# A change to a kernel

A Trainium2 kernel in raw Bass. Each change is traced through the code before it is run; then its result is given, and at the end why.

## The inputs

From the reference program:

~~~python
D_MODEL = 1024
BATCH = 1
SEQ = 512
DEPTH = 2
N_A_LAYERS = DEPTH // 2
N_B_LAYERS = DEPTH - N_A_LAYERS
D_FF = 4 * D_MODEL
NORM_EPS = 1e-6
CHUNK = 128
SGU_WIDTH = D_MODEL
SGU_GROUPS = 8
SGU_GROUP_DIM = SGU_WIDTH // SGU_GROUPS
N_HEADS = 16
N_KV_HEADS = 4
HEADS_PER_GROUP = N_HEADS // N_KV_HEADS
HEAD_DIM = D_MODEL // N_HEADS
CMP_BLOCK = 32
CMP_STRIDE = 16
CMP_HIDDEN = 4 * HEAD_DIM
SEL_BLOCK = 64
N_SELECT = 16
WINDOW = 512
Q_BLOCK = 16
N_BRANCH = 3
FORCE_SCORE = 1e4
DEPTH_2 = 1
D_MIX = D_MODEL
SB_HEADS = 8
SB_HEAD_DIM = 64
SB_WIDTH = SB_HEADS * SB_HEAD_DIM
DF_HEADS = 4
DF_HEAD_DIM = 64
DF_V_DIM = 2 * DF_HEAD_DIM
DF_QK_WIDTH = DF_HEADS * 2 * DF_HEAD_DIM
DF_WIDTH = DF_HEADS * DF_V_DIM
IN_COLS = 4 * SB_WIDTH + 2 * DF_QK_WIDTH + 2 * DF_WIDTH
BLOCK_Q = 128
EPS = 1e-6
_drawn_inputs = setup_inputs
def setup_inputs(seed=0):
    out = dict(first_inputs(seed))
    for name, value in second_inputs(seed + 1).items():
        if name != "x":
            out[name + "_2"] = value
    return out
def setup_inputs(seed=0):
    import zlib
    import numpy as np
    out = dict(_drawn_inputs(seed))
    spreads = {}
    factors = {'a_ln_b': 3.959,
     'cmp_b1': 6.476,
     'cmp_b2': 3.415,
     'norm_g_2': 8.0,
     'b_ada_2': 8.0,
     'q_norm_g_2': 8.0,
     'k_norm_g_2': 8.0,
     'lambda_q1_2': 4.761,
     'lambda_k1_2': 8.0,
     'lambda_q2_2': 64.0,
     'lambda_k2_2': 64.0,
     'subln_g_2': 36.606}
    for name, (base, spread) in spreads.items():
        noise = np.random.default_rng([zlib.crc32(name.encode()), seed]).standard_normal(out[name].shape)
        drawn = base * np.exp(spread * noise) if base else spread * noise
        out[name] = __import__('jax').numpy.asarray(drawn.astype(out[name].dtype))
    for name, factor in factors.items():
        out[name] = (out[name] * factor).astype(out[name].dtype)
    return out
~~~

## The kernel

This version passes the check below. Parts that the changes do not touch are left out, as marked.

~~~python
import math
import numpy as np
import concourse.bass as bass
from concourse import mybir
F32 = mybir.dt.float32
F32R = mybir.dt.float32r
BF16 = mybir.dt.bfloat16
ALU = mybir.AluOpType
ACT = mybir.ActivationFunctionType
AX_X = mybir.AxisListType.X
RADD = bass.bass_isa.ReduceOp.add
P = 128
T, D = 512, 1024
# ... lines 14 to 20 left out
HEADS, GROUPS, HD = 16, 4, 64
CMP, CMP_STRIDE, CMP_BLOCK = 31, 16, 32
LAM_INIT = 0.8 - 0.6 * math.exp(-0.3 * 0)
# ... lines 24 to 26 left out
Q_POS, Q_B2, Q_QG, Q_KG, Q_SUB, PAR2 = 0, 32, 33, 34, 35, 36
# ... lines 28 to 47 left out
SV_CHUNK, SG_CHUNK, DF_CHUNK, OUT_CHUNK = 48, 49, 50, 54
# ... lines 49 to 52 left out
def program(nc, x, c, ada_w, ada_b, norm_g, a_w_in, a_ln_g, a_ln_b, a_w_s, a_b_s, a_w_out, kv_ada_w,
# ... lines 54 to 57 left out
    def at(name, shape, dt, offset):
        return nc.alloc_sbuf_tensor_at(name, shape, dt, offset=offset)
# ... lines 60 to 63 left out
    X, _ = sb("X", [P, TT, D])
# ... lines 65 to 71 left out
    WH, o_w = sb("WH", [P, 4, 2048], F32R)
    MRAW, o_mraw = sb("MRAW", [P, 2, 4, 512])
    MACC, o_macc = sb("MACC", [P, 512])
    MROW, _ = sb("MROW", [P, 512])
    GB, _ = sb("GB", [P, 2, 512])
    GATE, o_gate = sb("GATE", [P, 3, D])
    RB, o_rb = sb("RB", [P, 2, 512])
    SQ, _ = sb("SQ", [P, 2, 512])
    sb("RK_END", [P, 32])
    IDENT, _ = sb("IDENT", [P, P])
    C1, _ = sb("C1", [P, PAR1])
    C02, _ = sb("C02", [P, P + PAR2])
    MCOL, _ = sb("MCOL", [P, P])
    AB, _ = sb("AB", [P, 2, 8])
    AB2, _ = sb("AB2", [P, 2, 8])
    SCT, _ = sb("SCT", [P, 2, 8])
    CS, _ = sb("CS", [P, 8])
    ST, _ = sb("ST", [P, 3, 8])
    EPST, _ = sb("EPST", [P, 1])
    GT, o_gt = sb("GT", [P, TT, GROUPS * 4 * 3])
    SM, _ = sb("SM", [P, 48])
    NS, _ = sb("NS", [P, 2, TT])
    ONES, _ = sb("ONES", [P, 1])
# ... lines 95 to 99 left out
    M3 = [at("M3a", [P, 4, 512], F32, o_w + 24576), at("M3b", [P, 4, 512], F32, o_y + 8192)]
# ... lines 101 to 114 left out
    VT = at("VT", [P, 2, TT, GROUPS * HD], F32, o_macc)
    RK = at("RK", [P, 2, 8, 130], F32, o_rb)
    CW1 = [at("CW1k", [P, 16, 256], F32, o_mraw), at("CW1v", [P, 16, 256], F32, o_hid)]
    w_at = [o_w]
    def scratch(name, shape, dt=F32):
        t = at(name, shape, dt, w_at[0])
        w_at[0] += -(-int(np.prod(shape[1:])) * 4 // 32) * 32
        assert w_at[0] <= o_w + 32768
# ... lines 123 to 126 left out
    W2K, W2V = scratch("W2K", [P, 2, 2, HD]), scratch("W2V", [P, 2, HD])
    B2V = scratch("B2V", [CMP, HD])
    KC = scratch("KC", [P, GROUPS, 2, 32], F32R)
    KCh, KCl = KC[:, :, 0, :], KC[:, :, 1, :]
    VC = scratch("VC", [P, GROUPS, 2 * HD])
    MD, IDB = scratch("MD", [P, P], BF16), scratch("IDB", [P, P], BF16)
    MCM = scratch("MCM", [P, TT, 32], BF16)
    assert w_at[0] <= o_w + 16384
    w_at[0] = o_w + 16384
# ... lines 136 to 139 left out
        ("SQT", o_hid), ("SKT", o_hid + 8192), ("SV", o_hid + 16384), ("SG", o_hid + 24576),
        ("DQ", o_y), ("DK", o_y + 8192), ("DG", o_mraw), ("DV", o_mraw + 8192))]
    SQT, SKT, SV, SG, DQ, DK, DG, DV = second
    SBH, SBL = at("SBH", [P, 4, T], F32R, o_hid), at("SBL", [P, 4, T], F32R, o_hid + 8192)
# ... lines 144 to 150 stand in the diff
    LOWER, LOWER_L = (at(n, [P, 768], dt, o_macc + 2048) for n, dt in (("LOWER", F32), ("LOWER_L", F32R)))
    LOWER_H = at("LOWER_H", [P, 640], F32R, o_macc + 5120)
    TRI, NON = (at(n, [P, P], F32R, o_rb + 2048 + 512 * i) for i, n in enumerate(("TRI", "NON")))
    MS, IDS = (at(n, [P, P], BF16, o_rb + 3072 + 256 * i) for i, n in enumerate(("MS", "IDS")))
# ... lines 155 to 165 left out
    def sem(name):
        return nc.alloc_semaphore(name)
    par1_in, par_in, ws_in, ln_in, bs_in = (sem(n) for n in ("par1_in", "par_in", "ws_in", "ln_in", "bs_in"))
    x_in = [sem(f"x_in{tt}") for tt in range(TT)]
    pool_c, ones_c = sem("pool_consts"), sem("ones")
    w_in = [sem(f"w_in{s}") for s in range(4)]
    w_hi, w_lo, w_used = sem("w_hi"), sem("w_lo"), sem("w_used")
    m_in = [sem("m_in0"), sem("m_in1")]
    m3_in, w_first, w_hi0 = [sem("m3_in0"), sem("m3_in1")], sem("w_first"), sem("w_hi_first_half")
    m_acc, m_red, m_c, m_post, gb_in = (sem(n) for n in ("m_acc", "m_red", "m_c", "m_post", "gb_in"))
    full, ev_a, ev_d = sem("full"), sem("ev_a"), sem("ev_d")
    tile_hi, tile_rdy = sem("tile_hi"), sem("tile_rdy")
    cols, act_c, coef = sem("cols"), sem("act_c"), sem("coef")
    n_sq, n_sd, n_rs, n_y, n_x, n_xn, n_full = (sem(n) for n in (
        "n_sq", "n_sd", "n_rs", "n_y", "n_x", "n_xn", "n_full"))
    coef0, x_raw, x_ev = sem("first_coefs"), sem("x_raw"), sem("x_scaled")
    mix_t, mix_w, mix_b, mix_e, mix_cr = (sem("mix_" + n) for n in (
        "turned", "weights", "bias", "bias_moved", "bias_ready"))
    relu_rdy, relu_sq = sem("relu_rdy"), sem("relu_sq")
    n_s1, n_bi, n_g1, n_ev, n_e2, t2_hi, t2_rdy = (sem(n) for n in (
        "n_first_sum", "n_first_bias", "n_first_gated", "n_turned", "n_turned2", "tile2_hi", "tile2_rdy"))
    ln_st, ln_sd, ln_v, mix_c = sem("ln_st"), sem("ln_sd"), sem("ln_v"), sem("mix_c")
    cw0_in, cw1_in = sem("cw0_in"), [sem("cw1_in0"), sem("cw1_in1")]
    cw_in, hc_f, hc_b, hc_r, kc_f, kc_r = (sem(n) for n in (
        "cw_in", "hc_full", "hc_bias", "hc_rdy", "kc_full", "kc_rdy"))
    k_hi, k_lo, kc_full32 = sem("k_hi"), sem("k_lo"), sem("kc_full32")
    vc_zero, vc_copies = sem("nsa_cmp_values_cleared"), sem("nsa_cmp_values_copied")
    a_sh, a_st, a_sc, a_mx, a_nm, a_ex, a_cs, a_rc = (sem("nsa_" + n) for n in (
# ... lines 194 to 201 stand in the diff
        "lam_in", "lam", "sq", "ss", "sd", "r", "n"))
    d_sl, d_sa, d_sb, d_sc, d_nm, d_ex, d_rc, d_nr, d_t, d_pt, d_pv, d_o = (sem("d_" + n) for n in (
        "slope", "staged_a", "staged_b", "scores", "negmax", "exp", "recip", "diff", "turned", "pt", "pv", "out"))
    d_sq, d_ss, d_sd, d_rs, d_on, d_ot, d_f = (sem("d_o_" + n) for n in (
        "sq", "ss", "sd", "rs", "on", "turned", "gated"))
    pool_passed, sync_passed = sem("pool_passed"), sem("sync_passed")
    out_rdy, out_done = sem("out_rdy"), sem("out_done")
    def cols_of(w, at_, n=512):
        return w.rearrange("(k p) n -> p k n", p=P)[:, :, bass.ds(at_, n)]
# ... lines 211 to 220 left out
    FF_MODS = (((), ((0, 0),), ((1, 0), (2, 0)), ((3, 0),), ((0, 1),), ((1, 1),), ((2, 1), (4, 0)), ((3, 1), (0, 2)),
                ((1, 2),), ((2, 2),), ((4, 1), (3, 2)), ((0, 3), (1, 3)), ((2, 3),), ((3, 3),), (), ()),
               ((), ((0, 0),), ((1, 0),), (), ((0, 1),), (), ((1, 1),), (), ((0, 2),), (), ((0, 3),), (), (), (), (), ()))
# ... lines 224 to 229 stand in the diff
        n = Count()
        def half_weight(w, col, u):
            src = w.rearrange("(k p) n -> p k n", p=P)[:, bass.ds(4 * (u % 2), 4), bass.ds(col, 512)]
# ... lines 233 to 246 left out
        def mod(which, chunk, gate=None):
# ... lines 248 to 267 left out
        def rows(dst, at_, src):
            k = src.shape[0]
            sp.dma_start(dst[at_:at_ + k, :], src).then_inc(par1_in if dst is PR1 else par_in, 16)
# ... lines 271 to 285 left out
        for half in range(2):
            s = slice(HD * half, HD * half + HD)
# ... lines 288 to 290 left out
        rows(PR2, Q_SUB, subln_g_2)
# ... lines 292 to 361 left out
        sp.dma_start(B2V[:], cmp_b2[1:2, :].to_broadcast([CMP, HD])).then_inc(cw_in, 16)
# ... lines 363 to 370 left out
        for i, v in enumerate((lambda_q1_2, lambda_q2_2, lambda_k1_2, lambda_k2_2)):
            sp.dma_start(LAM[:, i, :], v.to_broadcast([P, HD])).then_inc(lam_in, 16)
# ... lines 373 to 382 left out
    def pool_program(pool):
# ... lines 384 to 404 left out
        pool.tensor_tensor(flat(MIXC[:]), flat(MIXC[:]), flat(BS[:]), ALU.add).then_inc(mix_cr, 1)
# ... lines 406 to 425 left out
        def stage_hi(pair, e):
            s, q = slice(HD * e, HD * e + HD), 2 * (pair % 2) + e
# ... lines 428 to 431 left out
        def stage_lo(pair, e):
            s, o, q = slice(HD * e, HD * e + HD), slice(HD * (1 - e), HD * (1 - e) + HD), 2 * (pair % 2) + e
            pool.wait_ge(a_sh, 2 * pair + 2)
            pool.tensor_tensor(QS[o, q, :], QT[s, pair, :], QS[s, q, :].bitcast(F32), ALU.subtract).then_inc(a_st, 1)
            pool.wait_ge(a_st, 2 * pair + e + 1)
        def weights(u):
# ... lines 438 to 440 left out
            for at_, br_ in parts(u):
                w, c_ = PB[row(u) % 12][:, at_:at_ + L], 12 + 12 * (S % 2) + 6 * blk + 3 * e + 1 + br_
                pool.tensor_scalar(w, w, SM[:, c_:c_ + 1], None, ALU.mult).then_inc(a_ps, 1)
# ... lines 444 to 451 left out
        pool.tensor_copy(VC[32:64, :, HD:2 * HD], VC[0:32, :, 0:HD]).then_inc(vc_copies, 1)
        pool.wait_ge(vc_copies, 1)
        for S in range(SUPER):
# ... lines 455 to 487 left out
        pool.tensor_copy(MB[:], MBF[:]).then_inc(pool_c, 1)
        pool.memset(BONE[:], 0.0).then_inc(pool_c, 1)
        pool.wait_ge(pool_c, 26)
# ... lines 491 to 496 stand in the diff
            s = slice(HD * e, HD * e + HD)
            o = slice(HD * (1 - e), HD * (1 - e) + HD)
            if h >= 2:
                pool.wait_ge(z_z, 2 * h - 2)
            pool.tensor_copy(ZK[o, 0, :], SKT[s, j, :]).then_inc(z_sk, 1)
# ... lines 502 to 507 stand in the diff
                s, c_ = slice(HD * e, HD * e + HD), slice(256 * half, 256 * half + 256)
                pool.tensor_copy(FQ[s, e, c_], DQ[s, head, c_]).then_inc(staged, 1)
                pool.wait_ge(staged, 3 * head + 1 + e)
            pool.tensor_scalar(SID[:, half, :], IDENT[:], SLP[:, head:head + 1], None, ALU.mult
                               ).then_inc(staged, 1)
            pool.wait_ge(staged, 3 * head + 3)
        pool.wait_ge(z_r, 3 * SB_HEADS)
        pool.memset(FQ[:], 0.0).then_inc(pool_c, 1)
        pool.wait_ge(pool_c, 29)
# ... lines 517 to 522 stand in the diff
                pool.wait_ge(d_sc, 8 * h - 4 + 4 * half)
                stage_df(half, h)
    SUPER, PER = 2 * KT, 7
    UNITS = PER * SUPER
    TURN_LAG, COPY_LAG, VALUES_LAG = 12, 14, 16
    def unit(u):
        S, i = u // PER, u % PER
# ... lines 530 to 536 left out
        S, i, pair, qts, blk, br, e, L = unit(u)
        return ((0, 0), (L, 1)) if br is None else ((0, br),)
    def wide(u):
        S, i, pair, qts, blk, br, e, L = unit(u)
# ... lines 541 to 548 left out
        S, i = u // PER, u % PER
# ... lines 550 to 562 left out
    SB_BANK, SB_COL, SB_AT = (0, 1, 0, 2), (0, 0, P, 0), (0, 512, P, 768)
    SB_PART = ((0, 768, 0), (768, 1280, 1024))
# ... lines 565 to 567 left out
    def act_program(act):
# ... lines 569 to 593 left out
        def scaled(k, src, done):
            if k >= 2:
                act.wait_ge(tile_rdy, k - 1)
            act.activation(RB[:, k % 2, :], src, ACT.Identity, scale=AB[:, 0, k:k + 1],
# ... lines 598 to 742 left out
        def ff(second):
            def relu2(first_k):
                def evict(b, ps):
# ... lines 746 to 749 left out
                    act.activation(RB[:, k % 2, :], ps, ACT.Relu).then_inc(relu_rdy, 1)
                    act.wait_ge(relu_rdy, r + 1)
                    act.activation(HIDh[:, k, :], RB[:, k % 2, :], ACT.Square).then_inc(tile_hi, 1)
# ... lines 753 to 801 left out
        for j in range(2):
            for mo in range(2):
                act.wait_ge(hc_b, 4 * j + 2 * mo + 2)
                act.activation(HC[:, mo, :].rearrange("p (g c) -> p g c", c=CMP),
                               hidden(j, mo)[:, 1:129].rearrange("p (g c) -> p g c", c=32)[:, :, 0:CMP],
                               ACT.Gelu_apprx_tanh, bias=SM[:, 40 + 2 * j + mo:41 + 2 * j + mo]).then_inc(hc_r, 1)
            if j == 0:
                act.wait_ge(kc_f, 1)
                act.wait_ge(pool_c, 8)
                act.activation(KCF[:, :, 0:CMP], PS[:, 3, 0:GROUPS * CMP].rearrange("p (g c) -> p g c", c=CMP),
                               ACT.Identity,
                               bias=C02[:, P + Q_B2:P + Q_B2 + 1]).then_inc(kc_full32, 1)
        def exp(u):
            S, i, pair, qts, blk, br, e, L = unit(u)
            act.wait_ge(a_nm, u + 1)
            if i == 0:
                act.activation(PBC[S % 2][:], PBC[S % 2][:], ACT.Exp, scale=-1.0).then_inc(a_ex, 1)
# ... lines 819 to 822 left out
            for j, (at_, br_) in enumerate(parts(u)):
                c_ = 2 * (u % 4) + j
                a = act.activation(w[:, at_:at_ + L], PS[:, u % 3, at_:at_ + L], ACT.Exp, bias=SM[:, c_:c_ + 1],
                                   accum_out=SM[:, sums + br_:sums + br_ + 1])
            a.then_inc(a_ex, 1)
        def copy(u):
# ... lines 829 to 831 left out
            p = P if u % PER else HD
# ... lines 833 to 841 left out
        for t in range(UNITS + VALUES_LAG + 1):
# ... lines 843 to 846 left out
            S, at_ = (t - VALUES_LAG - PER) // PER, (t - VALUES_LAG) % PER
            if at_ == 0 and 0 <= S < SUPER:
# ... lines 849 to 860 left out
        def hi_two(u):
            if u % 2 == 0:
                act.wait_ge(w_used, u // 2)
            else:
                act.wait_ge(full, 4 * CHUNK_GROUP[(u - 3) // 2] + 4)
            hi(u)
        hi_two(2 * SG_CHUNK)
        chunk(to(lambda b: SV[:, b, :]), split=False)
        hi_two(2 * SG_CHUNK + 1)
        def sb_exp(h, part):
            f, t, _ = SB_PART[part]
            act.wait_ge(z_az, 2 * h + part + 1)
            act.activation(AZ[h % 2][:, f:t], AZ[h % 2][:, f:t], ACT.Exp).then_inc(z_e, 1)
        def sb_log(h, part):
            f, t, _ = SB_PART[part]
            act.wait_ge(z_e, 2 * h + part + 1)
            act.activation(AZ[h % 2][:, f:t], AZ[h % 2][:, f:t], ACT.Ln, bias=1.0).then_inc(z_l, 1)
        def sb_weights(h, i):
            b, f, t = ((1, 512, 768), (0, 0, 512), (2, 768, 1280))[i]
            act.wait_ge(z_r, 3 * h + i + 1)
            act.activation(AZ[h % 2][:, f:t], PS[:, 3 * (h % 2) + b, 0:t - f], ACT.Exp).then_inc(z_a, 1)
        def softplus_hi(h, part):
            f, t, _ = SB_PART[part]
            act.wait_ge(z_sp, 2 * h + part + 1)
            act.activation(SPH[h % 2][:, f:t], AZ[h % 2][:, f:t], ACT.Copy).then_inc(z_sh, 1)
        def lower_hi(h):
            act.wait_ge(z_c, 3 * h + 3)
            act.activation(LOWER_H[:], LOWER[:, 0:640], ACT.Copy).then_inc(z_ch, 1)
# ... lines 889 to 906 left out
                act.activation(DV[:, b, :], PS[:, 7, :], ACT.Copy).then_inc(ev_a, 1)
        def norm_root(i):
            act.wait_ge(dn_ss, i + 1)
# ... lines 910 to 917 stand in the diff
        for part in range(2):
            softplus_hi(0, part)
        gate_raw(1)
        lower_hi(0)
# ... lines 922 to 924 left out
        hi_two(2 * DF_CHUNK)
        gate_unit(3)
        hi_two(2 * DF_CHUNK + 1)
        n.group += 1
        for h in range(SB_HEADS):
            for i in range(3):
                sb_weights(h, i)
            if h < SB_HEADS - 1:
# ... lines 933 to 937 left out
            if h < SB_HEADS - 1:
                for part in range(2):
                    softplus_hi(h + 1, part)
            if h < SB_HEADS - 1:
                lower_hi(h + 1)
            for i in ((h,), (6, 7), ())[max(h - 5, 0)]:
                norm_root(i)
# ... lines 945 to 954 stand in the diff
        def df_exps(n_):
            for u in (2 * n_, 2 * n_ + 1):
                d = u % 6
# ... lines 958 to 961 left out
                act.activation(DB[d][:, 0:L], PS[:, u % 4, 0:L], ACT.Exp, bias=SM[:, u % 4:u % 4 + 1],
                               accum_out=SM[:, 4 + u % 4:5 + u % 4]).then_inc(d_ex, 1)
# ... lines 964 to 970 left out
        df_exps(1)
        for n_ in range(DF_STEPS + 1):
            if n_ + 2 < DF_STEPS:
# ... lines 974 to 979 stand in the diff
        act.wait_ge(d_ss, 4)
        act.activation(SM[:, 24:40], SM[:, 8:24], ACT.Sqrt, scale=1.0 / P, bias=EPST[:]).then_inc(d_sd, 1)
        for h in range(DF_HEADS):
# ... lines 983 to 987 left out
    def evict_raw(copy, done, b, ps):
        j = b // 2
        for e in range(2):
            h = 2 * (b % 2) + e
            two = ps[HD * e:HD * e + HD, :].rearrange("p (c m o) -> p o m c", m=8, o=2)
            for odd in range(2):
                last = copy(RK[HD * odd:HD * odd + HD, j, :, 1 + 32 * h:33 + 32 * h], two[:, odd])
# ... lines 995 to 997 left out
    PSF = PS[:].rearrange("p b n -> p (b n)")
    def column_of(m, count=1):
        at_ = 4 * (m == 8)
        return bank({6: 6, 7: 8, 8: 8, 9: 10}[m], 3)[:, at_:at_ + 4 * count]
    def dve_program(dve):
# ... lines 1003 to 1006 left out
        def lo(u, at_=None):
            dve.wait_ge(w_hi, at_ or u + 1)
            dve.tensor_tensor(WL[:, u % 4, 0:width(u)], RAW[:, u % 4, 0:width(u)],
                              WH[:, wslot(u), 0:width(u)].bitcast(F32), ALU.subtract).then_inc(w_lo, 1)
        def lo_half(u, i):
            s = slice(1024 * i, 1024 * i + 1024)
            dve.wait_ge(*((w_hi0, 1) if u == i == 0 else (w_hi, u + 1)))
            last = dve.tensor_tensor(WL[:, u % 4, s], RAW[:, u % 4, s], WH[:, u % 4, s].bitcast(F32), ALU.subtract)
# ... lines 1015 to 1017 left out
        def split_next():
            lo(2 * n.chunk + 2)
            lo(2 * n.chunk + 3)
        def mod_acc(vec, acc=MACC[:], after=None, part=range(KT), raw=None, m=None):
# ... lines 1022 to 1026 left out
            for k in part:
# ... lines 1028 to 1032 left out
                if k == 0:
                    dve.tensor_scalar(acc, src, vec[:, 0:1], None, ALU.mult).then_inc(m_acc, 1)
                else:
                    dve.wait_ge(m_acc, 8 * m + k)
                    dve.scalar_tensor_tensor(out=acc, in0=src, scalar=vec[:, k:k + 1], in1=acc,
                                             op0=ALU.mult, op1=ALU.add).then_inc(m_acc, 1)
        def mod_post(dst, gate=False):
            m = n.mod
            dve.wait_ge(m_red, m + 1)
            if gate:
                dve.wait_ge(gb_in, 32 * (n.gate + 1))
                dve.tensor_tensor(GB[:, 0, :], GB[:, 0, :], MROW[:], ALU.add).then_inc(m_c, 1)
# ... lines 1045 to 1047 left out
                else:
                    dve.tensor_tensor(dst, GB[:, 0, :], GB[:, 1, :], ALU.mult).then_inc(m_post, 1)
                n.gate += 1
            else:
                v = MROW[:].rearrange("p (a b) -> p a b", a=4)
                t = GB[:, 0, :].rearrange("p (a b) -> p a b", a=4)
                dve.tensor_tensor(t, v, IDENT[:, None, :].to_broadcast([P, 4, P]), ALU.mult).then_inc(m_c, 1)
                dve.wait_ge(m_c, m + 1)
                dve.tensor_reduce(dst, t, AX_X, ALU.add).then_inc(m_post, 1)
# ... lines 1057 to 1089 left out
        def head():
            def normed(tt):
# ... lines 1092 to 1094 left out
                dve.tensor_scalar(V[:, tt, :], X[:, tt, :], ST[:, 2, tt:tt + 1], None, ALU.mult).then_inc(n_xn, 1)
# ... lines 1096 to 1106 left out
            dve.tensor_copy(C02[:], PS[:, 5, 0:P + PAR2]).then_inc(ev_d, 1)
# ... lines 1108 to 1116 left out
            coefs(0, AB, 8, 0, C_NG, slice(0, 4)).then_inc(coef0, 1)
# ... lines 1118 to 1134 left out
            coefs(0, AB, 8, 0, C_NG, slice(4, 8)).then_inc(coef0, 1)
# ... lines 1136 to 1140 left out
        def norm(row, sets, from_psum, mods=()):
# ... lines 1142 to 1146 left out
            else:
                for tt in range(TT):
                    y = Y[:, tt, 0:512]
                    dve.wait_ge(n_s1, gated[0] + tt + 1)
                    dve.tensor_tensor(y, y, GATE[:, row, 0:512], ALU.mult).then_inc(n_g1, 1)
# ... lines 1152 to 1157 left out
            def add(tt):
                y = Y[:, tt, 512:1024]
                if not from_psum:
                    dve.wait_ge(full, 4 * tail + tt + 1)
                    dve.tensor_tensor(y, y, bank(tail, tt), ALU.add).then_inc(ev_d, 1)
            def gate_(tt):
                y = Y[:, tt, 512:1024]
                if from_psum:
                    dve.wait_ge(ev_a, freed(tail)[0] + tt + 1)
                    dve.tensor_tensor(y, bank(tail, tt), GATE[:, row, 512:1024], ALU.mult).then_inc(ev_d, 1)
                else:
                    dve.wait_ge(n_sq, sq[0] + 1)
                    dve.tensor_tensor(y, y, GATE[:, row, 512:1024], ALU.mult).then_inc(n_y, 1)
            def update(tt):
# ... lines 1172 to 1179 left out
                dve.scalar_tensor_tensor(out=X[:, tt, :], in0=Y[:, tt, :], scalar=ST[:, 2, tt:tt + 1],
                                         in1=X[:, tt, :], op0=ALU.mult, op1=ALU.add).then_inc(n_x, 1)
# ... lines 1182 to 1231 left out
        def split(src, dh, dl):
# ... lines 1233 to 1235 left out
            dve.tensor_tensor(dl, src, dh.bitcast(F32), ALU.subtract).then_inc(tile_rdy, 1)
# ... lines 1237 to 1243 left out
        def v_stats(i):
            def evict(b, ps):
                dve.wait_ge(ev_a, freed(n.group)[0] + b + 1)
                dve.bn_stats(LNS[:, b, i, :], V[:, b, 512 * i:512 * i + 512]).then_inc(ln_st, 1)
                if i == 1:
                    dve.wait_ge(ln_st, TT + 2 * b + 1)
                    dve.bn_aggr(SM[:, 2 * b:2 * b + 2], LNS[:, b].rearrange("p a b -> p (a b)")).then_inc(ln_st, 1)
# ... lines 1251 to 1260 left out
        for tt in range(TT):
            dve.tensor_scalar(V[:, tt, :], V[:, tt, :], SM[:, 2 * tt:2 * tt + 1], ST[:, 2, tt:tt + 1],
                              ALU.subtract, ALU.mult).then_inc(ln_v, 1)
        def mixed(k):
# ... lines 1265 to 1267 left out
            dve.scalar_tensor_tensor(out=s.rearrange("p (c t) -> p c t", c=TT),
# ... lines 1269 to 1271 left out
                                     op1=ALU.add).then_inc(mix_c, 1)
            dve.wait_ge(mix_c, 2 * k + 1)
            dve.wait_ge(ev_a, freed(g)[0] - 3 + k % 4)
            dve.tensor_tensor(UT[:, k, :], s, UT[:, k, :], ALU.mult).then_inc(mix_c, 1)
# ... lines 1276 to 1309 left out
        def mixer_out(row, sets, columns=False):
            def gated_half(b, ps):
                dve.wait_ge(m_post, n.mod)
                dve.wait_ge(ev_a, freed(n.group)[0] + b + 1)
                dve.tensor_tensor(Y[:, b, 0:512], ps, GATE[:, row, 0:512], ALU.mult).then_inc(ev_d, 1)
# ... lines 1315 to 1322 left out
        def ff(layer, sets):
            def relu2(first_k):
                def evict(b, ps):
# ... lines 1326 to 1329 left out
                    dve.scalar_tensor_tensor(out=SQ[:, k % 2, :], in0=RB[:, k % 2, :], scalar=1.0,
                                             in1=RB[:, k % 2, :], op0=ALU.mult, op1=ALU.mult).then_inc(relu_sq, 1)
                    dve.wait_ge(relu_sq, relus[0])
                    dve.wait_ge(tile_hi, his[0])
                    dve.tensor_tensor(HIDl[:, k, :], SQ[:, k % 2, :], HIDh[:, k, :].bitcast(F32),
                                      ALU.subtract).then_inc(tile_rdy, 1)
                    dve.sem_inc(ev_d, 1)
                return evict
            def add_y(q, i):
                def evict(b, ps):
# ... lines 1340 to 1343 left out
                    else:
                        dve.tensor_tensor(y, y, ps, ALU.add).then_inc(ev_d, 1)
# ... lines 1346 to 1384 left out
        def kv_br(br):
            def evict(b, ps):
                i = 2 * br + b
                if b < 2:
                    dve.wait_ge(k_hi, i + 1)
                    for e in range(2):
                        s, h = slice(HD * e, HD * e + HD), 2 * b + e
                        dve.tensor_tensor(KDl[s, br, h, :], ps[s, :], KDh[s, br, h, :].bitcast(F32),
                                          ALU.subtract).then_inc(k_lo, 1)
# ... lines 1394 to 1401 left out
        def hidden_bias(j, mo):
# ... lines 1403 to 1405 left out
            dve.tensor_tensor(b, ps[:, 0:1], C1[:, C_B1 + i:C_B1 + i + 1], ALU.add).then_inc(hc_b, 1)
            dve.wait_ge(hc_b, 2 * i + 1)
            dve.tensor_tensor(b, ps[:, 128:129], b, ALU.add).then_inc(hc_b, 1)
# ... lines 1409 to 1414 left out
        dve.tensor_tensor(KCl[:], KCF[:], KCh[:].bitcast(F32), ALU.subtract).then_inc(kc_r, 1)
        hidden_bias(1, 1)
        def compressed_values():
# ... lines 1418 to 1420 left out
            dve.tensor_tensor(VC[0:CMP, :, 0:HD], PS[0:CMP, 4, 0:GROUPS * HD].rearrange("p (g d) -> p g d", g=GROUPS),
                              B2V[:, None, :].to_broadcast([CMP, GROUPS, HD]), ALU.add).then_inc(kc_r, 1)
        def four(t):
            return t.rearrange("p (r c) -> p r c", r=4)
        def negmax(u):
            S, i, pair, qts, blk, br, e, L = unit(u)
            dve.wait_ge(a_sc, u + 1)
            if i == 0:
# ... lines 1429 to 1432 left out
                dve.tensor_reduce(w, two.rearrange("p r k c -> p r c k"), AX_X, ALU.add).then_inc(a_mx, 1)
                dve.wait_ge(a_mx, 2 * S + 1)
                dve.tensor_reduce(SM[:, 8:12], w, AX_X, ALU.max).then_inc(a_mx, 1)
                dve.wait_ge(a_mx, 2 * S + 2)
                dve.scalar_tensor_tensor(out=w, in0=SM[:, 8:12, None].to_broadcast([P, 4, 32]), scalar=FLOOR, in1=w,
                                         op0=ALU.max, op1=ALU.subtract).then_inc(a_nm, 1)
                return
            c_ = 2 * (u % 4)
            if br is None:
                m, v = SM[:, c_:c_ + 2], PS[:, u % 3, 0:2 * L].rearrange("p (h c) -> p h c", h=2)
            else:
                m, v = SM[:, c_:c_ + 1], PS[:, u % 3, 0:L]
# ... lines 1445 to 1450 left out
        def sums_of(S):
            return SM[:, 12 + 12 * (S % 2):24 + 12 * (S % 2)]
        def cmp_col(S):
            return sums_of(S).rearrange("p (r b) -> p r b", b=3)[:, :, 0:1]
        def cmp_sums(S):
            dve.wait_ge(a_ex, PER * S + 1)
            dve.tensor_reduce(cmp_col(S), four(PBC[S % 2][:]), AX_X, ALU.add).then_inc(a_cs, 1)
        def coefs_of(S):
# ... lines 1459 to 1466 left out
            dve.tensor_tensor(s_, GT[:, a:b + 1:b - a, 3 * head:3 * head + 6], s_, ALU.mult).then_inc(a_rc, 1)
        def weights(u):
            S, i, pair, qts, blk, br, e, L = unit(u)
            if i == 0:
                dve.wait_ge(a_rc, 3 * S + 3)
                dve.tensor_tensor(four(PBC[S % 2][:]), four(PBC[S % 2][:]), cmp_col(S).to_broadcast([P, 4, 32]),
                                  ALU.mult).then_inc(a_pc, 1)
                return
            w, c_ = weights_of(u)[:, 0:L], 6 * blk + 3 * e + 1 + br
            dve.tensor_scalar(w, w, sums_of(S)[:, c_:c_ + 1], None, ALU.mult).then_inc(a_pd, 1)
# ... lines 1477 to 1479 left out
        def out_lo(S):
            dve.wait_ge(a_oh, S + 1)
            dve.tensor_tensor(both(HIDl, S), PS[:, 6 + S % 2, 0:2 * P].rearrange("p (t c) -> p t c", c=P),
                              both(HIDh, S).bitcast(F32), ALU.subtract).then_inc(a_ol, 1)
        for t in range(UNITS + VALUES_LAG + 2):
# ... lines 1485 to 1493 left out
            S, at_ = (t - 8) // PER, (t - 8) % PER
            if 0 <= S < SUPER:
                if at_ == 0:
                    coefs_of(S)
                    weights(PER * S)
                elif at_ in (1, 4):
                    weights(PER * S + 3 * (at_ // 4 + 1))
# ... lines 1501 to 1503 left out
            if t == UNITS + 7:
                lo(2 * n.chunk)
# ... lines 1506 to 1509 left out
        lo(2 * n.chunk + 1)
# ... lines 1511 to 1514 left out
        lo(2 * SG_CHUNK)
        lo(2 * SG_CHUNK + 1)
        dve.tensor_scalar(SM[:, 40:41], C02[:, P + Q_QG:P + Q_QG + 1], 0.125, None, ALU.mult).then_inc(lam_c, 1)
        dve.wait_ge(lam_in, 64)
# ... lines 1519 to 1538 stand in the diff
            if h >= 1:
                dve.wait_ge(z_r, 3 * h)
            dve.tensor_copy(LOWER[:].rearrange("p (a b) -> p a b", a=2)[:, :, 0:P], sp[:, P:7 * P].rearrange("p (a b) -> p a b", a=2)[:, :, 0:P]
                            ).then_inc(z_c, 1)
            dve.tensor_tensor(LOWER[:, 512:640], sp[:, 640:768], sp[:, 0:P], ALU.add).then_inc(z_c, 1)
            dve.wait_ge(z_c, 3 * h + 2)
            dve.tensor_tensor(LOWER[:, P:384], sp[:, 256:512], LOWER[:, 384:640], ALU.add).then_inc(z_c, 1)
        def softplus_lo(h, part):
            f, t, _ = SB_PART[part]
            e = h % 2
            dve.wait_ge(z_sh, 2 * h + part + 1)
            if part == 0:
                dve.wait_ge(z_c, 3 * h + 3)
            dve.tensor_tensor(SPL[e][:, f:t], AZ[e][:, f:t], SPH[e][:, f:t].bitcast(F32), ALU.subtract
                              ).then_inc(z_sl, 1)
        def lower_lo(h):
            dve.wait_ge(z_ch, h + 1)
            dve.tensor_tensor(LOWER_L[:, 0:640], LOWER[:, 0:640], LOWER_H[:].bitcast(F32), ALU.subtract).then_inc(z_cl, 1)
        def sb_gate(h):
            e, j = h % 2, h // 2
            s = slice(HD * e, HD * e + HD)
            dve.wait_ge(z_pv, h + 1)
            if h >= 2:
                dve.wait_ge(z_ol, h - 1)
            ends = lambda t: t.rearrange("p (t c) -> p t c", c=P)[:, 0:TT:3, :]
# ... lines 1564 to 1576 stand in the diff
            dve.wait_ge(dn_sd, i + 1)
            dve.reciprocal(DSQ[i][:], DSQ[i][:]).then_inc(dn_r, 1)
            dve.wait_ge(dn_r, i + 1)
            dve.scalar_tensor_tensor(out=t, in0=t, scalar=gain, in1=DSQ[i][:], op0=ALU.mult, op1=ALU.mult
                                     ).then_inc(dn_n, 1)
        dve.wait_ge(pool_c, 28)
        for h in range(2):
            for part in range(2):
                minus_abs(h, part)
        for part in range(2):
            softplus(0, part)
        lower_sums(0)
# ... lines 1589 to 1603 stand in the diff
            if h < SB_HEADS - 1:
                softplus(h + 1, 1)
# ... lines 1606 to 1622 stand in the diff
            dve.sem_inc(tile_rdy, 1)
        n.group, n.chunk = 67, OUT_CHUNK
        def negmaxes(n_):
            for u in (2 * n_, 2 * n_ + 1):
                dve.wait_ge(d_sc, u + 1)
                dve.tensor_reduce(SM[:, u % 4:u % 4 + 1], PS[:, u % 4, 0:P * (n_ % TT + 1)], AX_X, ALU.max,
                                  negate=True).then_inc(d_nm, 1)
        def difference(n_):
# ... lines 1631 to 1635 left out
            dve.reciprocal(SM[:, r:r + 2], SM[:, a:a + 2]).then_inc(d_rc, 1)
            dve.wait_ge(d_rc, 2 * n_ + 1)
            dve.scalar_tensor_tensor(out=SM[:, 30 + n_ % 2:31 + n_ % 2], in0=SM[:, a:a + 1], scalar=SM[:, 41:42],
                                     in1=SM[:, r + 1:r + 2], op0=ALU.mult, op1=ALU.mult).then_inc(d_rc, 1)
            dve.wait_ge(d_rc, 2 * n_ + 2)
            dve.scalar_tensor_tensor(out=first[:, 0:L], in0=other[:, 0:L], scalar=SM[:, 30 + n_ % 2:31 + n_ % 2],
                                     in1=first[:, 0:L], op0=ALU.mult, op1=ALU.add).then_inc(d_nr, 1)
        def scaled_out(n_):
            i, r = n_ % TT, 8 + 2 * (n_ % 4)
# ... lines 1645 to 1658 stand in the diff
        for h in range(DF_HEADS):
            dve.wait_ge(d_sq, h + 1)
            dve.tensor_reduce(SM[:, 8 + 4 * h:12 + 4 * h], DB[h][:].rearrange("p (q d) -> p q d", q=TT), AX_X,
                              ALU.add).then_inc(d_ss, 1)
        dve.wait_ge(d_sd, 1)
        dve.reciprocal(SM[:, 8:24], SM[:, 24:40]).then_inc(d_rs, 1)
        dve.wait_ge(d_rs, 1)
        for h in range(DF_HEADS):
            t = DO[:, h, :].rearrange("p (q d) -> p q d", q=TT)
            dve.tensor_tensor(t, t, SM[:, 8 + 4 * h:12 + 4 * h][:, :, None].to_broadcast([P, TT, P]), ALU.mult
                              ).then_inc(d_on, 1)
        for h in range(DF_HEADS):
# ... lines 1671 to 1673 left out
            dve.scalar_tensor_tensor(out=DF[:, h % 2, :], in0=PS[:, h, :], scalar=SM[:, 43:44],
                                     in1=DG[:, h, :], op0=ALU.mult, op1=ALU.mult).then_inc(d_f, 1)
            his[0] += 1
            dve.wait_ge(tile_hi, his[0])
            dve.tensor_tensor(HTl[:, h + 4, :], DF[:, h % 2, :], HTh[:, h + 4, :].bitcast(F32), ALU.subtract
                              ).then_inc(tile_rdy, 1)
        n.tile += 8
        def add_out(i):
            def evict(b, ps):
                y, r, c_ = Y[:, b, 512 * i:512 * i + 512], X[:, b, 512 * i:512 * i + 512], slice(512 * i, 512 * i + 512)
                dve.wait_ge(full, 4 * n.group + b + 1)
                dve.tensor_tensor(y, ps, GATE[:, G_2, c_], ALU.mult).then_inc(ev_d, 1)
                dve.wait_ge(ev_d, freed(n.group)[1] + b + 1)
                dve.tensor_tensor(r, r, y, ALU.add).then_inc(out_rdy, 1)
# ... lines 1688 to 1690 left out
    def pe_program(pe):
# ... lines 1692 to 1709 left out
        def three(po, k, s, kind, th, tl, u, c_=slice(0, 512)):
# ... lines 1711 to 1915 left out
        for c_ in range(2):
# ... lines 1917 to 2106 left out
        def make_z(h):
            e, j = h % 2, h // 2
            own, other = slice(HD * e, HD * e + HD), slice(HD * (1 - e), HD * (1 - e) + HD)
            pe.wait_ge(z_sk, 2 * h + 2)
# ... lines 2111 to 2121 left out
            for b in (1, 2):
                pe.matmul(PS[:, 3 * e + b, 0:P], IDS[:], MS[:], start=False, stop=False, skip_group_check=True
                          ).then_inc(z_z, 1)
        def minus_sums(h):
            e = h % 2
            hi, lo = SPH[e], SPL[e]
            def add(m, b, c_, n_, src, at_):
                return pe.matmul(PS[:, 3 * e + b, c_:c_ + n_], m[:], src[:, at_:at_ + n_], start=False, stop=True,
                                 skip_group_check=True)
            pe.wait_ge(z_sl, 2 * h + 1)
# ... lines 2132 to 2137 left out
            pe.wait_ge(z_cl, h + 1)
# ... lines 2139 to 2141 left out
            pe.wait_ge(z_sl, 2 * h + 2)
# ... lines 2143 to 2147 left out
        def sb_values(h):
            a, bank_ = AZ[h % 2], 3 * (h % 2) + 1
            def outer(st, qt, start=False):
                at_ = SB_AT[3 - st] + P * (qt - st)
                return pe.matmul(PS[0:HD, bank_, P * qt:P * qt + P], SV[:, st, HD * h:HD * h + HD], a[:, at_:at_ + P],
                                 start=start, stop=False, skip_group_check=True)
            def inner(st, start=False):
                qt = max(st, 1)
                at_, n_ = SB_AT[3 - st] + P * (qt - st), P * (3 - qt)
# ... lines 2157 to 2178 left out
        for h in range(SB_HEADS):
# ... lines 2180 to 2191 left out
            if h < SB_HEADS - 2:
                pe.wait_ge(z_f, 2 * h + 2)
# ... lines 2194 to 2227 left out
        pe.wait_ge(z_f, 2 * SB_HEADS - 2)
# ... lines 2229 to 2231 left out
        pe.wait_ge(z_f, 2 * SB_HEADS)
        for n_ in range(DF_STEPS + 2):
# ... lines 2234 to 2284 left out
~~~

## The check

Each version is built for the chip and then run in the instruction-level simulator with its race detector on. The run must end, and the outputs must be finite and agree with the reference within bounds. A version can fail by a data race, a semaphore race, a deadlock, NaN or inf, wrong values, a read of memory that it has not written, or a refusal by the build. The simulator fills memory that was never written with NaN and refuses most reads of bytes that still belong to an earlier tile.

## Change 1, to the kernel above

~~~diff
--- before.py
+++ after.py
@@ -144,7 +144,6 @@
     DSQ = [at(f"DSQ{i}", [P, T], F32, o_mraw + 2048 * i if i < 7 else o_macc) for i in range(8)]
     LAM = at("LAM", [P, 4, HD], F32, o_macc)
     SLP = at("SLP", [P, 8], F32, o_gt)
-    SP_ = [at(f"SP{e}", [P, 1280], F32, o_w + 16384 + 5120 * e) for e in range(2)]
     AZ = [at("AZ0", [P, 1280], F32, o_w + 26624), at("AZ1", [P, 1280], F32, o_gate + 7168)]
     SPH = [at(f"SPH{e}", [P, 1280], F32R, o_w + 16384 + 5120 * e) for e in range(2)]
     SPL = [at("SPL0", [P, 1280], F32R, o_w + 26624), at("SPL1", [P, 1280], F32R, o_gate + 7168)]
@@ -194,8 +193,8 @@
         "staged_hi", "staged", "scores", "max", "negmax", "exp", "cmp_sums", "coef"))
     a_pc, a_pd, a_ps, a_t, a_pta, a_ptd, a_pv, a_oh, a_ol = (sem("nsa_" + n) for n in (
         "cmp_weights", "weights_dve", "weights_pool", "turned", "pt_act", "pt_dve", "pv", "out_hi", "out_lo"))
-    z_sk, z_z, z_rl, z_az, z_e, z_l, z_sp, z_sh, z_sl, z_c, z_ch, z_cl = (sem("sb_" + n) for n in (
-        "keys_staged", "z", "relu", "abs", "e", "log", "softplus", "softplus_hi", "softplus_lo", "lower", "lower_hi",
+    z_sk, z_z, z_az, z_e, z_l, z_sp, z_sh, z_sl, z_c, z_ch, z_cl = (sem("sb_" + n) for n in (
+        "keys_staged", "z", "abs", "e", "log", "softplus", "softplus_hi", "softplus_lo", "lower", "lower_hi",
         "lower_lo"))
     z_r, z_a, z_pv, z_f, z_oh, z_ol = (sem("sb_" + n) for n in ("rem", "a", "pv", "gated", "out_hi", "out_lo"))
     lam_in, lam_c, dn_sq, dn_ss, dn_sd, dn_r, dn_n = (sem("df_" + n) for n in (
@@ -224,6 +223,7 @@
     IN2 = (0, 1, 2, 3, 4, 5, 7, 6)
     SB_HEADS = 8
     DF_STEPS = DF_HEADS * TT
+    NORMED_LATE = {2: (0, 1), 4: (2, 3), 5: (4,), 6: (5,)}
     def norm_bank(i):
         return 6 if i < 7 else 0
     def sync_program(sp):
@@ -491,6 +491,13 @@
         for e in range(2):
             s = slice(HD * e, HD * e + HD)
             pool.memset(BONE[s, s], 1.0 / HD).then_inc(pool_c, 1)
+        def sb_split(h):
+            s, j = slice(HD * (h % 2), HD * (h % 2) + HD), h // 2
+            pool.wait_ge(z_f, 2 * h + 2)
+            pool.tensor_copy(SBH[s, j, :], RB[s, 0, :]).then_inc(z_oh, 1)
+            pool.wait_ge(z_oh, h + 1)
+            pool.tensor_tensor(SBL[s, j, :], RB[s, 0, :], SBH[s, j, :].bitcast(F32), ALU.subtract).then_inc(z_ol, 1)
+            pool.wait_ge(z_ol, h + 1)
         pool.wait_ge(ev_a, freed(61)[0])
         for h in range(SB_HEADS):
             e, j = h % 2, h // 2
@@ -502,6 +509,9 @@
             pool.wait_ge(z_sk, 2 * h + 1)
             pool.tensor_copy(ZK[o, 1, :], SQT[s, j, :]).then_inc(z_sk, 1)
             pool.wait_ge(z_sk, 2 * h + 2)
+            if h >= 2:
+                sb_split(h - 2)
+        sb_split(SB_HEADS - 2)
         def stage_df(half, head):
             staged = (d_sa, d_sb)[half]
             for e in range(2):
@@ -517,6 +527,7 @@
         pool.wait_ge(dn_n, 1)
         stage_df(0, 0)
         stage_df(1, 0)
+        sb_split(SB_HEADS - 1)
         pool.wait_ge(dn_n, 4)
         for h in range(1, DF_HEADS):
             for half in range(2):
@@ -910,8 +921,6 @@
             act.activation(DSQ[i][:], PS[:, norm_bank(i), :], ACT.Sqrt, bias=EPST[:]).then_inc(dn_sd, 1)
         for part in range(2):
             sb_exp(0, part)
-        act.wait_ge(lam_c, 3)
-        act.activation(SM[:, 34:36], SM[:, 32:34], ACT.Exp).then_inc(lam_c, 1)
         gate_raw(0)
         for part in range(2):
             sb_log(0, part)
@@ -945,10 +954,13 @@
             if h == SB_HEADS - 1:
                 act.wait_ge(ev_a, freed(n.group)[0] + 12)
                 act.activation(DG[:], DG[:], ACT.Silu)
-            if h % 2:
+            if h % 2 and h < SB_HEADS - 1:
                 hi_two(2 * DF_CHUNK + h + 1)
+            if h == SB_HEADS - 1:
+                act.wait_ge(lam_c, 3)
+                act.activation(SM[:, 34:36], SM[:, 32:34], ACT.Exp).then_inc(lam_c, 1)
             df_unit(2 * h + 1)
-            if h % 2:
+            if h % 2 and h < SB_HEADS - 1:
                 hi_two(2 * DF_CHUNK + h + 2)
         n.group, n.chunk = 67, OUT_CHUNK
         act.wait_ge(z_pv, SB_HEADS)
@@ -974,6 +986,8 @@
                 df_exps(n_ + 2)
             if n_ >= 1:
                 df_copy(n_ - 1)
+            if n_ in (4, 8):
+                hi_two(2 * OUT_CHUNK + n_ // 8)
         act.wait_ge(d_o, DF_STEPS)
         for h in range(DF_HEADS):
             act.activation(DB[h][:], DO[:, h, :], ACT.Square).then_inc(d_sq, 1)
@@ -1519,20 +1533,19 @@
         dve.tensor_tensor(LAM[:, 0:2, :], LAM[:, 0:2, :], LAM[:, 2:4, :], ALU.mult).then_inc(lam_c, 1)
         dve.wait_ge(lam_c, 2)
         dve.tensor_reduce(SM[:, 32:34], LAM[:, 0:2, :], AX_X, ALU.add).then_inc(lam_c, 1)
+        def z_of(h, part):
+            f, t, c_ = SB_PART[part]
+            return PSF[:, 1536 * (h % 2) + c_:1536 * (h % 2) + c_ + t - f]
         def minus_abs(h, part):
             f, t, c_ = SB_PART[part]
-            e, at_ = h % 2, 2 * h + part + 1
-            z = PSF[:, 1536 * e + c_:1536 * e + c_ + t - f]
-            dve.wait_ge(z_z, at_)
-            dve.tensor_scalar(SP_[e][:, f:t], z, 0.0, None, ALU.max).then_inc(z_rl, 1)
-            dve.wait_ge(z_rl, at_)
-            dve.scalar_tensor_tensor(out=AZ[e][:, f:t], in0=SP_[e][:, f:t], scalar=-2.0, in1=z,
-                                     op0=ALU.mult, op1=ALU.add).then_inc(z_az, 1)
+            dve.wait_ge(z_z, 2 * h + part + 1)
+            dve.tensor_scalar(AZ[h % 2][:, f:t].bitcast(mybir.dt.int32), z_of(h, part).bitcast(mybir.dt.int32), -2147483648, None, ALU.bitwise_or).then_inc(z_az, 1)
         def softplus(h, part):
             f, t, _ = SB_PART[part]
             e = h % 2
             dve.wait_ge(z_l, 2 * h + part + 1)
-            dve.tensor_tensor(AZ[e][:, f:t], SP_[e][:, f:t], AZ[e][:, f:t], ALU.add).then_inc(z_sp, 1)
+            dve.scalar_tensor_tensor(out=AZ[e][:, f:t], in0=z_of(h, part), scalar=0.0, in1=AZ[e][:, f:t],
+                                     op0=ALU.max, op1=ALU.add).then_inc(z_sp, 1)
         def lower_sums(h):
             sp = AZ[h % 2]
             dve.wait_ge(z_sp, 2 * h + 1)
@@ -1564,13 +1577,6 @@
             out_ = PS[:, 3 * e + 1, :]
             dve.tensor_tensor(ends(RB[s, 0, :]), ends(out_[0:HD, :]), ends(SG[s, j, :]), ALU.mult).then_inc(z_f, 1)
             dve.tensor_tensor(RB[s, 0, P:384], out_[HD:P, P:384], SG[s, j, P:384], ALU.mult).then_inc(z_f, 1)
-        def sb_split(h):
-            s, j = slice(HD * (h % 2), HD * (h % 2) + HD), h // 2
-            dve.wait_ge(z_f, 2 * h + 2)
-            dve.tensor_copy(SBH[s, j, :], RB[s, 0, :]).then_inc(z_oh, 1)
-            dve.wait_ge(z_oh, h + 1)
-            dve.tensor_tensor(SBL[s, j, :], RB[s, 0, :], SBH[s, j, :].bitcast(F32), ALU.subtract
-                              ).then_inc(z_ol, 1)
         def normed_tile(i):
             t = (DQ, DK)[i // 4][:, i % 4, :]
             gain = (SM[:, 40:41], C02[:, P + Q_KG:P + Q_KG + 1])[i // 4]
@@ -1589,15 +1595,11 @@
         for part in range(2):
             softplus_lo(0, part)
         lower_lo(0)
-        dve.wait_ge(lam_c, 4)
-        dve.tensor_tensor(SM[:, 42:43], SM[:, 35:36], SM[:, 34:35], ALU.subtract).then_inc(lam_c, 1)
-        dve.tensor_scalar(SM[:, 43:44], C02[:, P + Q_SUB:P + Q_SUB + 1], 1.0 - LAM_INIT, None, ALU.mult
-                          ).then_inc(lam_c, 1)
-        dve.wait_ge(lam_c, 6)
-        dve.tensor_scalar(SM[:, 41:42], SM[:, 42:43], -LAM_INIT, None, ALU.add).then_inc(lam_c, 1)
         for i in range(2):
             lo(2 * DF_CHUNK + i)
         for h in range(SB_HEADS):
+            for i in (6, 7) if h == SB_HEADS - 1 else ():
+                normed_tile(i)
             if h < SB_HEADS - 1:
                 softplus(h + 1, 0)
             sb_gate(h)
@@ -1606,17 +1608,16 @@
                 lower_sums(h + 1)
                 for part in range(2):
                     softplus_lo(h + 1, part)
-            sb_split(h)
             if h < SB_HEADS - 1:
                 lower_lo(h + 1)
+            if h % 2 and h < SB_HEADS - 1:
+                lo(2 * DF_CHUNK + h + 1)
             if h < SB_HEADS - 2:
-                for part in range(2):
-                    minus_abs(h + 2, part)
-            if h % 2:
-                for i in range(1, 3):
-                    if h + i < SB_HEADS + 1:
-                        lo(2 * DF_CHUNK + h + i)
-            for i in ((h,), (6, 7), ())[max(h - 5, 0)]:
+                minus_abs(h + 2, 0)
+                if h % 2:
+                    lo(2 * DF_CHUNK + h + 2)
+                minus_abs(h + 2, 1)
+            for i in NORMED_LATE.get(h, ()):
                 normed_tile(i)
         dve.wait_ge(z_ol, SB_HEADS)
         for _ in range(4):
@@ -1645,14 +1646,22 @@
             dve.wait_ge(d_pv, n_ + 1)
             dve.tensor_scalar(DO[:, n_ // TT, P * i:P * i + P], PS[:, 6 + n_ % 2, 0:P], SM[:, r:r + 1], None, ALU.mult
                               ).then_inc(d_o, 1)
-        dve.wait_ge(lam_c, 7)
         negmaxes(0)
         negmaxes(1)
+        dve.wait_ge(lam_c, 4)
+        dve.tensor_tensor(SM[:, 42:43], SM[:, 35:36], SM[:, 34:35], ALU.subtract).then_inc(lam_c, 1)
+        dve.tensor_scalar(SM[:, 43:44], C02[:, P + Q_SUB:P + Q_SUB + 1], 1.0 - LAM_INIT, None, ALU.mult
+                          ).then_inc(lam_c, 1)
+        dve.wait_ge(lam_c, 6)
+        dve.tensor_scalar(SM[:, 41:42], SM[:, 42:43], -LAM_INIT, None, ALU.add).then_inc(lam_c, 1)
+        dve.wait_ge(lam_c, 7)
         for n_ in range(DF_STEPS + 3):
             if n_ < DF_STEPS:
                 difference(n_)
             if n_ + 2 < DF_STEPS:
                 negmaxes(n_ + 2)
+            if n_ == 5:
+                lo(2 * OUT_CHUNK)
             if n_ >= 3:
                 scaled_out(n_ - 3)
         lo(2 * n.chunk + 1)
~~~

### Trace

1. Hunks in order.
- `SP_` removed (`o_w + 16384`, under `SPH`).
- Semaphore `z_rl` removed.
- `NORMED_LATE` added: `{2:(0,1), 4:(2,3), 5:(4,), 6:(5,)}`.
- `sb_split` moves from DVE to Pool: `RB`, `SBH`, `SBL`, `z_f`, `z_oh`, `z_ol`.
- ACT's lambda `Exp` moves to h=7: `SM[34:36]`, `lam_c`.
- ACT's `hi_two(108)`, `hi_two(109)` move to DF steps 4 and 8.
- `minus_abs` becomes one int32 OR, PSUM to `AZ`; `softplus` rereads z from PSUM.
- DVE's lambda tail moves behind `negmaxes(1)`.
- DVE's order of `normed_tile`, `lo` and `minus_abs` changes; `lo(108)` moves to n_=5.

2. `minus_abs`: ORing the sign bit into an fp32 word gives -|z|, as z-2·max(z,0) did. The Trainium skill's page on DVE scalar operands says bit-vector mode passes raw bits and takes a raw 32-bit immediate. -2147483648 is exactly 0x80000000 as int32. How the builder encodes it is not printed; the value fits int32 and is also exact in fp32, so a conversion by value to int32 reaches the same number. There is one PSUM input, of a 4-byte dtype, and the output is in SBUF. Legal.

3. `softplus`: (z max 0)+log(1+exp(-|z|)) is right. One input is PSUM, the other SBUF, in place on `AZ`. Is z still in PSUM? For h=0, part 0 reads flat columns 0:768 (bank 0, half of bank 1) and part 1 reads 1024:1536 (bank 2). For h=1 the base is 1536, banks 3 to 5. The PE changes these in `minus_sums(h)`, which first waits `z_sl >= 2h+1`. That comes from `softplus_lo(h,0)`, which waits `z_c >= 3h+3`. The last `z_c` sum reads sp columns of both parts, and DVE issues both `softplus` parts before it. `lower_sums` opens with `z_sp >= 2h+1`; its second wait is in an unprinted line. DVE is a strict FIFO, and the PSUM read of part 1 precedes two waited `z_c` instructions. So z is intact and no PE write meets the read.

4. Is another writer in those banks during the longer life of z? While `softplus(h+1)` reads one triple, `sb_weights(h)`, `sb_values(h)` and `sb_gate(h)` use the other. `make_z(h+2)` goes to the triple of h, after `z_f >= 2h+2`. `norm_bank(7)` is bank 0, of even heads; head 6's softplus ran in trip 5, and its reads ended before `minus_sums(6)`. `softplus(7)` reads banks 3 to 5. No overlap is found.

5. The removed `SP_` and `z_rl`: the printed users of both were `minus_abs` and `softplus`, both rewritten. `AZ[e]` is now written as soon as `z_z` of head h+2 allows; that follows `z_f` of head h, hence its `z_pv`, so the PE has finished reading the weights. Wait counts on `z_az` keep one increment per part.

6. Pool `sb_split`. In trip 2, Pool stages keys of head 2, then waits `z_f >= 2`, met by `sb_gate(0)`. It copies, waits `z_oh >= 1`, subtracts, and waits `z_ol >= 1`. `sb_gate(2)` waits `z_ol >= 1`. In trip 7, split(5) needs `z_f >= 12`; `sb_gate(7)` waits `z_ol >= 6`, met. split(6) follows the loop and split(7) follows `stage_df(1,0)`. Could the latter close a cycle? Pool first waits `z_r >= 24` and `dn_n >= 1`, neither depending on split(7). DVE's `z_ol >= 8` precedes `negmaxes`, and before scores the PE waits for `z_f` and Pool's staging, not for `z_ol`. No cycle.

7. Does the new engine's write collide? `SBH` lies over `SQT` and `SBL` over `SKT`. split(h-2) writes rows and j of head h-2, whose `make_z` ended before its `z_f`; Pool stages head h from other rows or j. `RB` halves alternate by parity, guarded by `z_ol`. Pool touches no PSUM here. The GPSIMD page warns that cores are not ordered between Pool instructions, yet input and output partitions match and `z_oh` is waited on anyway. Each semaphore has a single incrementer. DVE's four `tile_rdy` increments follow `z_ol >= 8`.

8. Norm tiles. `DSQ0..3` lie over `DG`, and `DSQ4..6` over `DV[0..2]`. `IN2` ends 7, 6, consistent with `DG` in units 8 to 11 (h=4, 5) and `DV` in 12 to 15 (h=6, 7). New completion: tiles 0, 1 at h=2; 2, 3 at h=4; 4 at h=5; 5 at h=6; 6, 7 at the start of h=7. Unit 8 meets 0 and unit 10 meets 2, both earlier in program terms. Unit 12 meets tile 4, and unit 13 meets tile 5 at the end of h=6. Is the order enforced? The waits inside `df_unit` are left out. In the version before, tile 6 ran at the end of h=6 after `lower_lo(7)`, and unit 14 followed at ACT's h=7, with no printed z chain between them; that is consistent with an explicit `dn_n` wait but does not show it. This stays the open point.

9. If those waits exist, do they deadlock? Unit 13 would need `dn_n` 6. DVE's `normed_tile(5)` needs `dn_sd` 6, from `norm_root(5)` in ACT's h=5, and otherwise h=6 softplus work that ACT issues before `norm_root` there. Unit 14 would need tile 6, needing `norm_root(6)` in ACT's h=6. Both are available.

10. `lo` order. h=1: lo(102), `minus_abs(3,0)`, lo(103), `minus_abs(3,1)`. lo(103) needs ACT's hi(103), after `df_unit(3)`. `sb_exp(3)` comes after `sb_weights(2)` by the printed structure, so ACT does not need `minus_abs(3,1)` first. h=5 gives 106, 107 likewise; the `DG` tiles involved ended at h=4. h=7 splits nothing.

11. Out weights: ACT at n_=4 runs `df_exps(6)`, `df_copy(3)`, then hi(108). These need `negmaxes(6)` (DVE n_=4) and `difference(3)` (n_=3). DVE's lo(108) at n_=5 waits `w_hi >= 109`, so it is served. hi(109) at n_=8 serves the final `lo(2 * n.chunk + 1)`, with n.chunk=54. Each unit is split once. Later splitting makes the output weights ready later. `wslot` is not printed, so slot overlap with DF buffers cannot be checked.

12. Lambda: DVE reaches `lam_c` 3 before the loop. ACT waits 3 and gives 4 at h=7; DVE waits 4, then 6, then 7 before `difference(0)` reads `SM[41]`. `negmaxes` write `SM[0:4]`, ACT's sums `SM[4:8]`. The `SM[24:40]` square root follows `d_o` 16, after the reads of 34 and 35. `SM[40]` was covered by `lam_c >= 2` before any norm tile. The move is ordered.

13. Weighing: no printed line gives a fault. The largest residual risk is a race of `DV` or `DG` eviction against delayed `DSQ` reads, then the immediate's encoding. The riskiest new access is `softplus` rereading z from PSUM, closed by `pe.wait_ge(z_sl, 2 * h + 1)`. The forecast is a pass.

Verdict before the run: it passes the check (chance of passing: 82 in 100).

### Result

The version passed the check. It also gave the right result on a Trainium2 chip.

## Why change 1 passed

A near version failed with a data race:

~~~text
RaceCondition: Single-core race (core 0)
READ(DSQ0_147) without proper synchronization with prior op WRITE(DSQ0_147) which is DVE instruction #1373, but this READ is only synchronized with DVE instructions through #1367.
Prior Instruction I-6421 : DVE Reciprocal wait:S[df_sd]>=1 out=[dt.float32@DSQ0_147_set:[[512, 128], [1, 512]]] in=[dt.float32@DSQ0_147_set:[[512, 128], [1, 512]]]  update:S[df_r]++1
[cut]
~~~

From that version to this one:

~~~diff
--- before.py
+++ after.py
@@ -1620,6 +1620,4 @@
             for i in NORMED_LATE.get(h, ()):
                 normed_tile(i)
-            for i in ((h,), (6, 7), ())[max(h - 5, 0)]:
-                normed_tile(i)
         dve.wait_ge(z_ol, SB_HEADS)
         for _ in range(4):
~~~

The easiest break is the count in `normed_tile`. `dve.wait_ge(dn_r, i + 1)` guards the read of `DSQ[i]` by a total. It protects only if each tile runs once and in index order. The removal of `for i in ((h,), (6, 7), ())[max(h - 5, 0)]:` keeps that: `NORMED_LATE` gives 0, 1 at h=2, then 2, 3 at h=4, 4 at h=5, 5 at h=6, and `for i in (6, 7) if h == SB_HEADS - 1 else ():` gives 6, 7.

The near version keeps both loops. Tiles 0 and 1 run at h=0 and h=1, so `dn_r` is already 2. At h=2 tile 0 runs again. Its reciprocal rewrites `DSQ0`, and `dve.wait_ge(dn_r, 1)` passes on the old increment. The next `scalar_tensor_tensor` then reads `DSQ0` with nothing ordering it after that write. The message names the reciprocal as the write but cuts off the reader; this pair is the likely one.

The count rule comes from the code, the missing order from the message. The Vector engine page agrees that program order there does not make a read after a write safe. That the second pass would also normalize the tile wrongly is not run.

The trace in hindsight. The forecast was right. Two statements of step 3 are false, though its conclusion holds. The `z_c` sums read only `sp` columns 0 to 767, all of part 0, so they do not depend on part 1 by data; its read is ordered because DVE issues both `softplus` parts before `lower_sums`. The second wait of `lower_sums` is also not unprinted: the lines run on without a gap, and it is `dve.wait_ge(z_r, 3 * h)`, for `h >= 1`. Steps 3 to 5 carried the reread of z, and step 8 listed each tile once, in the order 0 to 7, which is what the near version breaks. The trace did not name `dn_r` or say that its wait needs exactly one reciprocal per tile, so the closest risk was left unclosed. The open doubts were the immediate's encoding in step 2 and the delayed `DSQ` reads against `DG` and `DV` in step 8. The run settles both for the simulator, and the right result on the chip supports the encoding there. Steps 8, 9 and 11 rested partly on left-out lines: the unit order and waits of `df_unit`, and `wslot`.

To carry over. When a change reschedules calls whose waits use fixed totals such as `i + 1`, list every call site that remains and check that each index runs once and in order; a repeated call passes its wait on the earlier increment.
